# A change to a kernel

A Trainium2 kernel in raw Bass. Each change is traced through the code before it is run; then its result is given, and at the end why.

## The inputs

From the reference program:

~~~python
D_MODEL = 1024
BATCH = 1
SEQ = 256
DEPTH = 1
CONV_CH = 512
CONV_WIDTH = 31
N_HEADS = 8
HEAD_DIM = 64
ATTN_W = N_HEADS * HEAD_DIM
MOBA_BLOCK = 256
MOBA_TOPK = 3
Q_CHUNK = 128
N_EXPERTS = 32
TOP_K = 4
D_FF = D_MODEL
SWIGLU_LIMIT = 7.0
SWIGLU_ALPHA = 1.702
MOE_ROWS = 256
N_IN = 2 * CONV_CH + 3 * ATTN_W + 2 * D_MODEL
EPS = 1e-6
kernel_name = "hybrid_conformer_moba_moe_block"
_drawn_inputs = setup_inputs
def setup_inputs(seed: int = 0) -> dict:
    key = jax.random.key(seed)
    ks = jax.random.split(key, 20)
    L, D, C, A, E, F = DEPTH, D_MODEL, CONV_CH, ATTN_W, N_EXPERTS, D_FF
    n = jax.random.normal
    f32 = jnp.float32
    return {
        "x": n(ks[0], (BATCH, SEQ, D), f32),
        "norm1_g": 1.0 + 0.01 * n(ks[1], (L, D), f32),
        "w_in": n(ks[2], (L, D, N_IN), f32) * D ** -0.5,
        "b_gates": 0.01 * n(ks[3], (L, 2 * D), f32),
        "conv_dw": n(ks[4], (L, CONV_WIDTH, C), f32) * CONV_WIDTH ** -0.5,
        "conv_dw_b": 0.01 * n(ks[5], (L, C), f32),
        "conv_ln_g": 1.0 + 0.01 * n(ks[6], (L, C), f32),
        "conv_ln_b": 0.01 * n(ks[7], (L, C), f32),
        "w_conv_out": n(ks[8], (L, C, D), f32) * C ** -0.5,
        "q_norm_g": 1.0 + 0.01 * n(ks[9], (L, HEAD_DIM), f32),
        "k_norm_g": 1.0 + 0.01 * n(ks[10], (L, HEAD_DIM), f32),
        "w_attn_out": n(ks[11], (L, A, D), f32) * A ** -0.5,
        "w_out": n(ks[12], (L, D, D), f32) * D ** -0.5,
        "norm2_g": 1.0 + 0.01 * n(ks[13], (L, D), f32),
        "w_router": n(ks[14], (L, D, E), f32) * D ** -0.5,
        "b_router": 0.01 * n(ks[15], (L, E), f32),
        "w_up_gate": n(ks[16], (L, E, D, 2 * F), f32) * D ** -0.5,
        "b_up_gate": 0.01 * n(ks[17], (L, E, 2 * F), f32),
        "w_down": n(ks[18], (L, E, F, D), f32) * F ** -0.5,
        "b_down": 0.01 * n(ks[19], (L, E, D), f32),
    }
def setup_inputs(seed=0):
    import zlib
    import numpy as np
    out = dict(_drawn_inputs(seed))
    spreads = {}
    factors = {'norm1_g': 2.987,
     'b_gates': 8.0,
     'conv_dw_b': 8.72,
     'conv_ln_g': 68.217,
     'conv_ln_b': 76.35,
     'q_norm_g': 22.674,
     'k_norm_g': 8.0,
     'b_router': 10.332,
     'b_up_gate': 25.768,
     'b_down': 95.153,
     'norm2_g': 12.052}
    for name, (base, spread) in spreads.items():
        noise = np.random.default_rng([zlib.crc32(name.encode()), seed]).standard_normal(out[name].shape)
        drawn = base * np.exp(spread * noise) if base else spread * noise
        out[name] = __import__('jax').numpy.asarray(drawn.astype(out[name].dtype))
    for name, factor in factors.items():
        out[name] = (out[name] * factor).astype(out[name].dtype)
    return out
~~~

## The kernel

This version passes the check below. Parts that the changes do not touch are left out, as marked.

~~~python
import concourse.bass as bass
from concourse import mybir
from contextlib import ExitStack
F32 = mybir.dt.float32
F32R = mybir.dt.float32r
I32 = mybir.dt.int32
U32 = mybir.dt.uint32
ALU = mybir.AluOpType
ACT = mybir.ActivationFunctionType
AX = mybir.AxisListType
P = 128
T = 256
MT = T // P
D = 1024
KD = D // P
# ... lines 16 to 23 left out
FF = 1024
# ... lines 25 to 31 left out
ITEMS = TOPK * T // SLOTS + E
# ... lines 33 to 37 left out
UPS = 2
DOWNS = 1
# ... lines 40 to 43 left out
def hybrid_block(nc, x, norm1_g, w_in, b_gates, conv_dw, conv_dw_b, conv_ln_g, conv_ln_b, w_conv_out,
# ... lines 45 to 47 left out
    with ctx:
        def sb(name, shape, dt=F32):
            return ctx.enter_context(nc.sbuf_tensor(name, shape, dt))
        def sem(name):
            return ctx.enter_context(nc.semaphore(name))
# ... lines 53 to 55 left out
        UP_EVEN, EVEN_AT = sb_placed("up_even", KD * 2 * FF)
# ... lines 57 to 67 left out
        def part(name, at, column, n):
            return nc.alloc_sbuf_tensor_at(name, [P, n], F32R, offset=at + 4 * column)
        w_lo = [part("w_lo0", E_AT, 0, 4096), part("w_lo1", DOWN_AT, 0, 4096), part("w_lo2", DOWN_AT, 4096, 4096)]
        w_hi = [part("w_hi0", EVEN_AT, 0, 4096), part("w_hi1", EVEN_AT, 4096, 4096)]
        u_r = [part(n, EVEN_AT, 8192 + 2048 * i, 2048)[:, :].rearrange("p (k t) -> p k t", k=KD)
               for i, n in enumerate(("u_hi", "u_lo"))]
        ao_r = [part(n, ODD_AT, 4096 + 1024 * i, 1024)[:, :].rearrange("p (k t) -> p k t", k=KC)
                for i, n in enumerate(("ao_hi", "ao_lo"))]
        cv_r = [part(n, ODD_DOWN_AT, 2048 + 1024 * i, 1024)[:, :].rearrange("p (k t) -> p k t", k=KC)
                for i, n in enumerate(("cv_hi", "cv_lo"))]
# ... lines 78 to 85 left out
        hp = tmp(8192, KC * (T + TAPS - 1), a=KC)
# ... lines 87 to 108 left out
        past = REG_R[0:E, 1024:1024 + ITEMS]
        ACT_A, ACT_B, ACT_C = [REG_M[:, 256 * i:256 * i + 256] for i in range(3)]
        actT = REG_R[:, 896:1152].rearrange("p (r s) -> p r s", r=KD)
        XT = REG_R[:, 0:KD * SLOTS].rearrange("p (k s) -> p k s", k=KD)
# ... lines 113 to 119 stand in the diff
        ident = sb("ident", [P, P])
        tri = REG_M[:, 768:768 + P]
        ones = REG_M[:, 896:896 + P]
        iota = sb("iota", [P, T + 1])
# ... lines 124 to 150 left out
        before = REG_M[0:E, 562:562 + E]
# ... lines 152 to 159 left out
        gslot = sb("gslot", [P, 1])
        bup = sb("bup", [P, 512])
        sel = sb("sel", [P, P])
        ys = sb("ys", [P, 2, 512], F32R)
        hotT = sb("hotT", [P, MT, P], F32R)
# ... lines 165 to 167 left out
        bank = [ctx.enter_context(nc.psum_tensor(f"bank{i}", [P, 512], F32)) for i in range(8)]
        UP, ROWS, GA, YB = bank[0:4]
        GT = ROWS[2 * E:4 * E, T:2 * T]
# ... lines 171 to 174 left out
        PARTS = bank[6:8]
        COUNTS = UP[0:E, 2 * E:2 * E + 1]
        MEAN_BANK, VAR_BANK = bank[4:6]
# ... lines 178 to 183 stand in the diff
        first_half_used = sem("first_half_used")
        g0_in = [sem(f"g0_in{c}") for c in range(4)]
        up_in = [[sem(f"up_in{a}_{c}") for c in range(UPS)] for a in range(2)]
        up_row = [sem(f"up_row{k}") for k in range(2)]
        last_up = [sem(f"last_up{c}") for c in range(UPK)]
        last_in = [sem(f"last_in{c}") for c in range(5)]
        down_in = [[sem(f"down_in{a}_{c}") for c in range(DOWNS)] for a in range(2)]
        pool_const, expert_const = sems("pool_const expert_const")
        act_step, dve_step, pool_step = sems("act_step dve_step pool_step")
        bank_full = [sem(f"bank_full{i}") for i in range(4)]
        bank_free = [sem(f"bank_free{i}") for i in range(4)]
        ssx, rstd_ready, rstd_row, u_ready, par_full, par_ready = sems("ssx rstd_ready rstd_row u_ready par_full par_ready")
        w_hi_ready, w_lo_ready, u_hi_ready, u_lo_ready = sems("w_hi_ready w_lo_ready u_hi_ready u_lo_ready")
        mix_hi, mix_lo, cv_hi, cv_lo, o_hi = sems("mix_hi mix_lo cv_hi cv_lo o_hi")
        q_copied, qk_std, rqk_ready, qk_scaled, qkT_full, qkT_ready = sems("q_copied qk_std rqk_ready qk_scaled qkT_full qkT_ready")
        s_full, nmx_ready, exp_done, rsm_ready = sems("s_full nmx_ready exp_done rsm_ready")
        p_scaled, t_full, t_read, pv_done, o_read = sems("p_scaled t_full t_read pv_done o_read")
        a_ready, cv_done, csum_ready, norm_ready, cT_ready = sems("a_ready cv_done csum_ready norm_ready cT_ready")
        slopes_set, mean_full, var_full, conv_std, conv_rstd, rstd_full = sems("slopes_set mean_full var_full conv_std conv_rstd rstd_full")
        gates_ready, mix_ready, out_half = sems("gates_ready mix_ready out_half")
        std2, rstd2, v0_ready, expg, tab_ready = sems("std2 rstd2 v0_ready expg tab_ready")
        parts_full, parts_copied, logits_second, counts_full, counts_read = sems("parts_full parts_copied logits_second counts_full counts_read")
        gate_ready, wide_ready, cum_ready = sems("gate_ready wide_ready cum_ready")
        gt_full, gt_copied, turn_copied, lead_ready, order_ready = sems("gt_full gt_copied turn_copied lead_ready order_ready")
        hot_built, rest_built, sel_ready, gathered, rows_turned = sems("hot_built rest_built sel_ready gathered rows_turned")
        xt_ready, scattered_left, scattered, hotT_full, hotT_ready = sems("xt_ready scattered_left scattered hotT_full hotT_ready")
        up_done = [sem(f"up_done{c}") for c in range(UPS)]
# ... lines 211 to 217 stand in the diff
        ATT_W, CONV_W, OUT_W = GROUPS, GROUPS + 1, GROUPS + 2
        watt = w_attn_out.rearrange("(k p) n -> p k n", p=P)
        wconv = w_conv_out.rearrange("(k p) n -> p k n", p=P)
        wout = w_out.rearrange("(k p) n -> p k n", p=P)
        def half_source(i, b):
            ks, ns = slice(4 * b, 4 * b + 4), slice(512 * b, 512 * b + 512)
            if i < GROUPS:
                return win[:, ks, 512 * i:512 * i + 512]
# ... lines 226 to 277 left out
        def _(sp):
            for m in range(MT):
                sp.dma_start(hx[:, m, :], x[m * P:(m + 1) * P, :]).then_inc(x_in[m], 16)
            def up_part(a, c, n):
                return (UP_EVEN, UP_ODD)[a][:, n * c:n * c + n]
# ... lines 283 to 288 left out
            def load_up_rows(a, first, end, e):
                n = 2 * FF
                sp.dma_start((UP_EVEN, UP_ODD)[a][:, n * first:n * end],
                             w_up_gate[e, :, :].rearrange("(p k) n -> p (k n)", k=KD)[:, n * first:n * end]
                             ).then_inc(up_in[a][first // UPK], 16)
            def load_down(a, first, end, e):
                n = 2 * D
                sp.dma_start((DOWN_EVEN, DOWN_ODD)[a][:, n * first:n * end],
                             w_down[e, :, :].rearrange("(p r) n -> p (r n)", r=KD)[:, n * first:n * end]
# ... lines 298 to 302 left out
            def load_parameters():
# ... lines 304 to 308 left out
                for r, src in ((16, conv_dw_b), (20, conv_ln_g), (24, conv_ln_b)):
                    sp.dma_start(rows[r:r + 4, :], src.rearrange("(r c) -> r c", c=P)).then_inc(par_in, 16)
                sp.dma_start(g2c[:], norm2_g.rearrange("(p k) -> p k", k=KD)).then_inc(par_in, 16)
                sp.dma_start(brt[:], b_router.partition_broadcast(P)).then_inc(small_in, 16)
# ... lines 313 to 319 stand in the diff
            load_parameters()
            used(sp, 0)
            load_down(1, 2, 4, 1)
            load_up(0, 3, 0)
# ... lines 324 to 364 left out
            def fetch_up(a, e, items):
                n = UPK * 2 * FF
                for c in range(UPS):
                    sp.wait_ge(up_done[c], items)
                    sp.dma_start(up_part(a, c, n), w_up_gate[bass.ds(e, 1), :, :].rearrange("e (p k) n -> p (e k n)", k=KD)[:, n * c:n * c + n]
                                 ).then_inc(up_in[a][c], 16)
            def fetch_up_sooner(a, e, items):
                n = 2 * FF
                for first, end, c, done in ((0, 1, 0, up_row[0]), (1, 2, 0, up_row[1]), (2, 4, 0, up_done[0]),
                                            (4, 6, 1, up_done[1]), (6, 8, 1, up_done[1])):
                    sp.wait_ge(done, items)
# ... lines 376 to 378 left out
            def fetch_down(a, e, items):
                n = DOWNK * D
                for c in range(DOWNS):
                    sp.wait_ge(down_done[c], items)
                    sp.dma_start(down_part(a, c, n), w_down[bass.ds(e, 1), :, :].rearrange("e (p r) n -> p (e r n)", r=KD)[:, n * c:n * c + n]
                                 ).then_inc(down_in[a][c], 16)
            def fetch_last_up(a, e, items):
                n = 2 * FF
                src = w_up_gate[bass.ds(e, 1), :, :].rearrange("e (p k) n -> p (e k n)", k=KD)
                sp.wait_ge(up_done[0], items)
                sp.dma_start(up_part(a, 0, UPK * n), src[:, 0:UPK * n]).then_inc(up_in[a][0], 16)
                sp.wait_ge(up_done[1], items)
                for c in range(UPK):
                    sp.dma_start(up_part(a, UPK + c, n), src[:, n * (UPK + c):n * (UPK + c + 1)]).then_inc(last_up[c], 16)
            def fetch_last_down(a, e, items):
                n = 2 * D
                sp.wait_ge(down_done[DOWNS - 1], items)
# ... lines 396 to 402 left out
            def fetch(t, a, down, up=fetch_up):
                items = items_before(t - 1)
# ... lines 405 to 425 left out
        def _(pool):
# ... lines 427 to 433 left out
            nc.gpsimd.iota(iota[:], [[1, T + 1]], base=0, channel_multiplier=0,
# ... lines 435 to 437 left out
            nc.gpsimd.iota(dist[:, P:3 * P], [[-1, T]], base=P, channel_multiplier=1,
# ... lines 439 to 442 left out
            nc.gpsimd.affine_select(out=dist[:, P:3 * P], in_=dist[:, P:3 * P], compare_op=ALU.is_ge, fill=FAR,
                                    base=P, pattern=[[-1, T]], channel_multiplier=1).then_inc(pool_const, 1)
# ... lines 445 to 463 left out
        def _(act):
# ... lines 465 to 472 left out
            for m in range(MT):
                act.wait_ge(x_in[m], 16)
                step(nc.scalar.activation(junk, hx[:, m, :], ACT.Square, accum_out=st[:, m:m + 1]))
# ... lines 476 to 483 stand in the diff
                    half_used(act, i - 2, b)
                hi, _, w = w_split(i, b)
                nc.scalar.activation(hi, w, ACT.Identity).then_inc(w_hi_ready, 1)
            weights_high(0, 1)
            for half in range(2):
                act.wait_ge(u_ready, half + 1)
                ks = slice(4 * half, 4 * half + 4)
                nc.scalar.activation(u_r[0][:, ks, :], uT[:, ks, :], ACT.Identity).then_inc(u_hi_ready, 1)
# ... lines 492 to 494 left out
            nc.scalar.activation(aT[:, 2:4, :], bank[(U_G + 1) % 4][:].rearrange("p (a b) -> p a b", a=2),
                                 ACT.Identity).then_inc(bank_free[(U_G + 1) % 4], 1)
# ... lines 497 to 505 left out
            for i, t in enumerate((qn, kn)):
                for m in range(MT):
                    u = U_G + 4 + 2 * i + m
                    full(act, u)
                    nc.scalar.activation(t[:, m, :], bank[u % 4][:], ACT.Identity).then_inc(q_copied, 1)
# ... lines 511 to 518 left out
            nc.scalar.activation(rqk[:], ssqk[:], ACT.Sqrt, bias=epst[:], scale=1.0 / HD).then_inc(qk_std, 1)
            for m in range(MT):
                u = U_G + 8 + m
                full(act, u)
                nc.scalar.activation(vv[:, m, :], bank[u % 4][:], ACT.Identity).then_inc(bank_free[u % 4], 1)
# ... lines 524 to 531 left out
            for i in range(16):
                if i == 1:
                    act.wait_ge(par_ready, 4)
                    for j in range(4):
                        t, m = divmod(j, 2)
                        act.wait_ge(qkT_full, j + 1)
                        nc.scalar.activation((qT, kT)[t][:, :, m * P:(m + 1) * P], bank[4 + j][:].rearrange("p (a b) -> p a b", a=4),
                                             ACT.Identity, scale=(qg, kg)[t]).then_inc(qkT_ready, 1)
# ... lines 540 to 548 left out
                if 0 <= h < HEADS:
                    act.wait_ge(rsm_ready, h + 1)
                    s = sc[h % 3]
                    nc.scalar.activation(s[:, 0:P], s[:, 0:P], ACT.Identity, scale=rsm[:, h % 2, 0:1]).then_inc(p_scaled, 1)
                    nc.scalar.activation(s[:, P:3 * P], s[:, P:3 * P], ACT.Identity, scale=rsm[:, h % 2, 1:2]).then_inc(p_scaled, 1)
                h = i - EXPS - 2
                if 0 <= h < HEADS:
# ... lines 556 to 558 left out
                    nc.scalar.activation(pT[h % 2], T_BANK[:, 0:384].rearrange("p (a b) -> p a b", a=3),
                                         ACT.Identity).then_inc(t_read, 1)
                c, odd = divmod(i - EXPS - 4, 2)
                if 0 <= c < KC and not odd:
                    act.wait_ge(pv_done, 2 * c + 2)
                    nc.scalar.activation(ao_r[0][:, c, :], O_BANK[:, 0:T], ACT.Identity).then_inc(o_hi, 1)
# ... lines 565 to 579 left out
            nc.scalar.activation(st[:, 8:10], VAR_BANK[:, 0:MT], ACT.Sqrt, bias=epst[:], scale=1.0 / CC).then_inc(conv_std, 1)
            for c in range(KC):
                if c % 2 == 0:
                    act.wait_ge(norm_ready, c // 2 + 1)
                nc.scalar.activation(cv[:, c, :], xc[:, c, :], ACT.Silu, bias=lnb[:, c:c + 1], scale=lng[:, c:c + 1]).then_inc(cT_ready, 1)
            for b in range(2):
                act.wait_ge(cT_ready, 2 * b + 2)
                nc.scalar.activation(cv_r[0][:, 2 * b:2 * b + 2, :], cv[:, 2 * b:2 * b + 2, :], ACT.Identity).then_inc(cv_hi, 1)
# ... lines 588 to 591 left out
            for b in range(4):
# ... lines 593 to 595 left out
                nc.scalar.activation(u_r[0][:, 2 * b:2 * b + 2, :], mixT[:, 2 * b:2 * b + 2, :], ACT.Identity).then_inc(mix_hi, 1)
# ... lines 597 to 603 left out
            step(nc.scalar.activation(st[:, 20:22], st[:, 22:24], ACT.Identity, bias=epst[:], scale=1.0 / D))
            for m in range(MT):
                freed(act, U_OUT + 2 + m)
                step(nc.scalar.activation(junk2[:, 512:1024], hx[:, m, 512:1024], ACT.Square, accum_out=st[:, 12 + m:13 + m]))
                nc.scalar.activation(st[:, 14 + m:15 + m], st[:, 12 + m:13 + m], ACT.Sqrt, bias=st[:, 20 + m:21 + m], scale=1.0 / D).then_inc(std2, 1)
# ... lines 609 to 614 left out
                nc.scalar.activation(ev[:, m, :], lg[:, m, 0:E], ACT.Exp, bias=st[:, 16 + m:17 + m]).then_inc(expg, 1)
            act.wait_ge(gt_full, 1)
            nc.scalar.activation(gT[:], GT, ACT.Identity).then_inc(gt_copied, 1)
            act.wait_ge(cum_ready, 1)
            for half in range(2):
                act.dma_start(bdown[half * E:(half + 1) * E, :], b_down[:, 512 * half:512 * half + 512]).then_inc(bdown_in, 16)
            items = act.value_load(cum[0:1, E:E + 1], min_val=1, max_val=ITEMS - 1)
            def sigmoid(count):
                act.wait_ge(clip_ready, count)
                nc.scalar.activation(ACT_B, ACT_A, ACT.Sigmoid, scale=ALPHA).then_inc(sigm_ready, 1)
                act.wait_ge(hotT_ready, count + 1)
                act.wait_ge(scattered, count)
            with act.Fori(0, items - 1) as n:
                sigmoid(n + 1)
                for half, done in enumerate((down_left, down_done[DOWNS - 1])):
                    act.wait_ge(done, n + 1)
# ... lines 631 to 640 stand in the diff
                act.wait_ge(out_first, half + 1)
                act.dma_start(out[0:P, 512 * half:512 * half + 512], outs[:, 0, 512 * half:512 * half + 512]).then_inc(out_sem, 16)
        @block.vector
        def _(dve):
            steps = [0]
            def done(ins):
# ... lines 647 to 649 left out
            def step(ins):
                dve.wait_ge(dve_step, done(ins))
            nc.vector.memset(hotT[:].bitcast(F32), 0.0).then_inc(hotT_ready, 1)
            nc.vector.memset(ys[:].bitcast(F32), 0.0).then_inc(y_ready, 2)
            dve.wait_ge(g1_in, 16)
            for b in range(4):
                u = U_XT + b
                full(dve, u)
                for k in (2 * b, 2 * b + 1):
                    ins = nc.vector.tensor_scalar(xg[:, k, :], bank[u % 4][:, k % 2 * T:(k % 2 + 1) * T], g1c[:, k:k + 1], None, ALU.mult)
# ... lines 660 to 666 left out
            for half in range(2):
                ks = slice(4 * half, 4 * half + 4)
                nc.vector.tensor_tensor(uT[:, ks, :], xg[:, ks, :], RSTD_BANK[:, 0:T].unsqueeze(1).to_broadcast([P, 4, T]),
                                        ALU.mult).then_inc(u_ready, 1)
            step(nc.vector.tensor_copy(rstd_c, RSTD_BANK[:, 0:T]))
            def weights_low(i, b):
                hi, lo, w = w_split(i, b)
                dve.wait_ge(w_hi_ready, 2 * i + b)
                nc.vector.tensor_tensor(lo, w, hi.bitcast(F32), ALU.subtract).then_inc(w_lo_ready, 1)
            weights_low(0, 1)
            for half in range(2):
                dve.wait_ge(u_ready, half + 1)
                dve.wait_ge(u_hi_ready, half + 1)
                ks = slice(4 * half, 4 * half + 4)
                nc.vector.tensor_tensor(u_r[1][:, ks, :], uT[:, ks, :], u_r[0][:, ks, :].bitcast(F32), ALU.subtract).then_inc(u_lo_ready, 1)
            full(dve, U_G)
            nc.vector.tensor_tensor(aT[:, 0:2, :], bank[U_G % 4][:].rearrange("p (a b) -> p a b", a=2),
                                    rstd_c.unsqueeze(1).to_broadcast([P, 2, T]), ALU.mult).then_inc(bank_free[U_G % 4], 1)
# ... lines 685 to 690 left out
            nc.vector.tensor_scalar(par[:, 28:29], PAR_BANK[:, 28:29], HD ** -0.5, None, ALU.mult).then_inc(par_ready, 1)
# ... lines 692 to 709 left out
            for b in range(2):
                for u in (U_G + b, U_G + 2 + b):
                    freed(dve, u)
                nc.vector.tensor_tensor(hp[:, 2 * b:2 * b + 2, TAPS - 1:], aT[:, 2 * b:2 * b + 2, :],
                                        sq[:, 2 * b:2 * b + 2, :], ALU.mult).then_inc(a_ready, 1)
# ... lines 715 to 732 left out
            nc.vector.tensor_tensor(rqk[:, 0:MT * HEADS], rqk[:, 0:MT * HEADS], steep[:], ALU.mult).then_inc(rqk_ready, 1)
            dve.wait_ge(rqk_ready, 2)
            dve.wait_ge(q_copied, 4)
            for i, t in enumerate((qn, kn)):
                v = t.rearrange("p m (h d) -> p (m h) d", d=HD)
                f = rqk[:, i * 16:i * 16 + 16].unsqueeze(2).to_broadcast([P, 16, HD])
                nc.vector.tensor_tensor(v, v, f, ALU.mult).then_inc(qk_scaled, 1)
# ... lines 740 to 743 left out
            def attention_low(c):
                dve.wait_ge(o_hi, c + 1)
                nc.vector.tensor_tensor(ao_r[1][:, c, :], O_BANK[:, 0:T], ao_r[0][:, c, :].bitcast(F32), ALU.subtract).then_inc(o_read, 1)
# ... lines 747 to 792 left out
            for b in range(2):
                nc.vector.tensor_tensor(conv_half(xc, b), conv_half(xc, b), VAR_BANK[:, T:2 * T].unsqueeze(1).to_broadcast([P, 2, T]),
                                        ALU.mult).then_inc(norm_ready, 1)
            weights_low(CONV_W, 0)
            def att_mix(b):
                u = U_ATT + b
                full(dve, u)
                nc.vector.tensor_tensor(mixT[:, 2 * b:2 * b + 2, :], bank[u % 4][:].rearrange("p (a b) -> p a b", a=2),
                                        gates[:, 8 + 2 * b:10 + 2 * b, :], ALU.mult).then_inc(bank_free[u % 4], 1)
            freed(dve, LAST_USE[GROUPS - 1])
            att_mix(0)
            for b in range(2):
                dve.wait_ge(cT_ready, 2 * b + 2)
                dve.wait_ge(cv_hi, b + 1)
                nc.vector.tensor_tensor(conv_half(cv_r[1], b), conv_half(cv, b), conv_half(cv_r[0], b).bitcast(F32), ALU.subtract).then_inc(cv_lo, 1)
# ... lines 808 to 811 left out
            def mix_add(b):
# ... lines 813 to 816 left out
                nc.vector.tensor_tensor(prod, bank[u % 4][:].rearrange("p (a b) -> p a b", a=2),
                                        gates[:, 2 * b:2 * b + 2, :], ALU.mult).then_inc(bank_free[u % 4], 1)
# ... lines 819 to 821 left out
            def mix_low(b):
                dve.wait_ge(mix_hi, b + 1)
                m = slice(2 * b, 2 * b + 2)
                nc.vector.tensor_tensor(u_r[1][:, m, :], mixT[:, m, :], u_r[0][:, m, :].bitcast(F32), ALU.subtract).then_inc(mix_lo, 1)
# ... lines 826 to 841 left out
            def build_hot(slot, e):
                for m in range(MT):
                    nc.vector.tensor_scalar(hot[:, m, :], slot, pos[:, m, e], st[:, 6 + m:7 + m], ALU.is_equal, ALU.mult).then_inc(hot_built, 1)
            def build_rest(slot, e):
                for m in range(MT):
# ... lines 847 to 849 left out
                    nc.vector.tensor_scalar(gcur[:, m:m + 1], gate[:, m, e], 1.0, None, ALU.mult).then_inc(rest_built, 1)
            def build_sel(e):
                nc.vector.tensor_scalar(sel[:], quarter_of[:], pick[:, e], None, ALU.mult).then_inc(sel_ready, 1)
# ... lines 853 to 861 left out
            for m in range(MT):
# ... lines 863 to 866 left out
                for b in range(2):
                    u = U_U2T + 2 * m + b
                    full(dve, u)
                    nc.vector.tensor_tensor(u2T[:, 4 * b:4 * b + 4, m * P:(m + 1) * P],
                                            bank[u % 4][:].rearrange("p (a b) -> p a b", a=4),
                                            g2c[:, 4 * b:4 * b + 4].unsqueeze(2).to_broadcast([P, 4, P]),
                                            ALU.mult).then_inc(bank_free[u % 4], 1)
# ... lines 874 to 891 left out
            nc.vector.tensor_scalar(st[:, 16:18], top[:, :, 0, 0], -1.0, None, ALU.mult).then_inc(v0_ready, 1)
            dve.wait_ge(counts_full, 1)
            dve.wait_ge(expert_const, 4)
            nc.vector.tensor_scalar(wide[:], COUNTS, float(WIDE), later[:], ALU.is_gt, ALU.mult).then_inc(wide_ready, 1)
# ... lines 896 to 902 left out
            nc.vector.scalar_tensor_tensor(pos[:], tb[:, 0:2 * E].rearrange("p (m e) -> p m e", m=MT), 1.0, msk[:],
                                           ALU.add, ALU.mult).then_inc(bank_free[U_TAB % 4], 1)
            full(dve, U_WIDE)
            w = bank[U_WIDE % 4][0:E, 0:1]
            step(nc.vector.scalar_tensor_tensor(key[:, 0:1], exp_col[:, 1:2], -2.0, w, ALU.add, ALU.subtract))
            step(nc.vector.tensor_scalar(key[:, 1:2], w, float(WIDE_EVERY), WIDE_FIRST + 0.5, ALU.mult, ALU.add))
            dve.wait_ge(wide_ready, 1)
            step(nc.vector.tensor_scalar(key[:, 2:3], key[:, 1:2], key[:, 0:1], wide[:], ALU.subtract, ALU.mult))
            nc.vector.tensor_tensor(key[:, 3:4], key[:, 2:3], key[:, 0:1], ALU.add).then_inc(bank_free[U_WIDE % 4], 1)
            freed(dve, U_TAB)
            build_hot(iota[:, 1:1 + SLOTS], slice(0, 1))
            dve.wait_ge(expg, 2 * MT)
            step(nc.vector.reciprocal(st[:, 18:20], st[:, 18:20]))
            for m in range(MT):
                nc.vector.scalar_tensor_tensor(gate[:, m, :], ev[:, m, :], st[:, 18 + m:19 + m], msk[:, m, :], ALU.mult, ALU.mult).then_inc(gate_ready, 1)
            freed(dve, U_WIDE)
            def rows_turn(n, rows):
                dve.wait_ge(gathered, n + 1)
                nc.vector.transpose(XT, rows[:, 0:256].rearrange("p (f k) -> p k f", k=KD)).then_inc(rows_turned, 1)
            def rows_scale(n):
                dve.wait_ge(rows_turned, n + 1)
                nc.vector.tensor_tensor(XT, XT, g2c[:].unsqueeze(2).to_broadcast([P, KD, SLOTS]), ALU.mult).then_inc(xt_ready, 1)
# ... lines 925 to 928 left out
            rows_turn(0, GA)
# ... lines 930 to 934 left out
            rows_scale(0)
# ... lines 936 to 938 left out
            done(nc.vector.tensor_copy(cum[0:1, T_FIRST:T_FIRST + E + 1], ib[0:1, 0:E + 1]))
            done(nc.vector.tensor_copy(cum[0:1, T_EXPERT:T_EXPERT + ITEMS], ib[0:1, 64:64 + ITEMS]))
            step(nc.vector.tensor_tensor(trow, iota[0:1, 0:ITEMS], ib[0:1, 128:128 + ITEMS], ALU.subtract))
# ... lines 942 to 944 left out
            def slot_of(n):
                j = dve.value_load(cum[0:1, bass.ds(n + T_TILE, 1)], min_val=0, max_val=MAX_TILES - 1)
                return iota[:, bass.ds(j * SLOTS + 1, SLOTS)]
            dve.wait_ge(gate_ready, MT)
            dve.wait_ge(cum_ready, 1)
            items = dve.value_load(cum[0:1, E:E + 1], min_val=1, max_val=ITEMS - 1)
            def tile(n, count):
                build_rest(slot_of(n), bass.ds(expert_of(n), 1))
                following = expert_of(n + 1)
                build_hot(slot_of(n + 1), bass.ds(following, 1))
                dve.wait_ge(up_done[0], count)
                build_sel(bass.ds(following, 1))
                dve.wait_ge(up_done[UPS - 1], count)
                nc.vector.tensor_scalar(ACT_A, UP[:, 0:256], LIMIT, None, ALU.min).then_inc(clip_ready, 1)
                nc.vector.tensor_scalar(ACT_C, UP[:, 256:512], LIMIT, -LIMIT, ALU.min, ALU.max).then_inc(lin_ready, 1)
                dve.wait_ge(lin_ready, count)
                dve.wait_ge(clip_ready, count)
                nc.vector.scalar_tensor_tensor(ACT_C, ACT_C, 1.0, ACT_A, ALU.add, ALU.mult).then_inc(moe_step, 1)
                dve.wait_ge(moe_step, count)
                dve.wait_ge(sigm_ready, count)
                nc.vector.tensor_tensor(ACT_A, ACT_C, ACT_B, ALU.mult).then_inc(act_ready, 1)
                dve.wait_ge(act_ready, count)
                nc.vector.transpose(actT, ACT_A.rearrange("p (f r) -> p r f", r=KD)).then_inc(actT_ready, 1)
                dve.wait_ge(hotT_full, count)
                nc.vector.tensor_copy(hotT[:], GA[:, 0:T].rearrange("p (m t) -> p m t", m=MT)).then_inc(hotT_copied, 1)
                nc.vector.tensor_copy(gslot[:], GA[:, T:T + 1]).then_inc(hotT_ready, 1)
                rows_turn(count, ROWS)
                rows_scale(count)
            with dve.Fori(0, items - 1) as n:
                tile(n, n + 1)
                dve.wait_ge(y_ready, 2 * n + 2)
                for half in range(2):
                    r = slice(half * 64, half * 64 + 64)
                    dve.wait_ge(y_high, 2 * n + half + 1)
# ... lines 979 to 984 stand in the diff
        @block.tensor
        def _(pe):
            mm = nc.tensor.matmul
# ... lines 988 to 994 left out
            pe.wait_ge(hotT_ready, 1)
            for j in range(WARM):
                mm(acc[j % 4][:, 0:T], hotT[:, 0, :], hotT[:].rearrange("p m t -> p (m t)"), start=True, stop=True)
            pe.wait_ge(pool_const, 1)
            for m in range(MT):
                pe.wait_ge(x_in[m], 16)
                for b in range(4):
                    for k in (2 * b, 2 * b + 1):
                        c = k % 2 * T + m * P
# ... lines 1004 to 1011 left out
            def product3(o, lhs, rhs, n, ks=None, before=None):
                for k in ks or range(n):
                    if before and k % 2 == 0:
                        before(k)
                    for i, (a, b) in enumerate(((0, 0), (0, 1), (1, 0))):
# ... lines 1017 to 1029 left out
            def first_group_bank(low):
# ... lines 1031 to 1035 left out
                for c in range(2):
                    ins = product3_by_part(bank[u % 4][:, c * T:(c + 1) * T], lambda a, k: w[a][:, k, (2 + c) * P:(3 + c) * P],
                                           lambda a, k: u_r[a][:, k, :], KD, low)
                ins.then_inc(bank_full[u % 4], 1)
            def channel_group_bank(i, b, before=None):
                split(i, b)
                w = w_whole(i)
                u = group_use(i, b)
                claim(u)
                for c in range(2):
                    ch = 2 * b + c
                    ins = product3(bank[u % 4][:, c * T:(c + 1) * T], lambda a, k: w[a][:, k, ch * P:(ch + 1) * P],
                                   lambda a, k: u_r[a][:, k, :], KD, before=before if c == 0 else None)
                ins.then_inc(bank_full[u % 4], 1)
            claim(U_G)
            for c in range(2):
                for k in range(KD):
                    if c == 0 and k % 2 == 0:
                        freed(pe, U_XT + k // 2)
                        pe.wait_ge(g0_in[k // 2], 16)
                    ins = mm(bank[U_G % 4][:, c * T:(c + 1) * T], w_whole(0)[2][:, k, c * P:(c + 1) * P], xg[:, k, :],
                             start=(k == 0), stop=(k == KD - 1))
                    if c == 0 and k == 3:
                        rstd_broadcast()
# ... lines 1060 to 1071 stand in the diff
                        ins = mm(o, lhs(x, k), rhs(y, k), start=(clear and k == 0 and i == 0),
                                 stop=(b == 1 and k == KD // 2 - 1 and i == 2), skip_group_check=True)
                return ins
            def token_group(i, base):
# ... lines 1076 to 1088 left out
            def channel_group(i, after):
                for b in range(2):
                    split(i, b)
                    w = w_half(i, b)
                    for c in range(KC):
# ... lines 1094 to 1096 left out
                        ins = half_products(bank[u % 4][:, c % 2 * T:(c % 2 + 1) * T], lambda a, k: w[a][:, k, c * P:(c + 1) * P],
# ... lines 1098 to 1104 left out
            def out_product(i, m, first, end, before=None):
                b = first // (KD // 2)
                w = w_half(i, b)
                u = U_OUT + 2 * (i - OUT_W) + m
                if first == 0:
                    claim(u)
                for k in range(first - 4 * b, end - 4 * b):
# ... lines 1112 to 1123 left out
            def scores(c):
# ... lines 1125 to 1131 left out
                for i, (r, _) in enumerate(pair):
                    mm(S_BANKS[i][:, P:3 * P], qT[r, c, P:T], kT[r, c, :], start=True, stop=True).then_inc(s_full, 1)
# ... lines 1134 to 1140 left out
            def attend(c):
# ... lines 1142 to 1150 left out
                for i, r in enumerate(pair):
                    mm(O_BANK[r, P:T], v[i][1], pT[i][:, 2, :], start=False, stop=True).then_inc(pv_done, 1)
# ... lines 1153 to 1189 left out
            def conv_mean():
                pe.wait_ge(nmx_ready, 2 * HEADS)
                pe.wait_ge(csum_ready, 1)
                mm(MEAN_BANK[:, 0:T], ones[:], csum, start=True, stop=True).then_inc(mean_full, 1)
# ... lines 1194 to 1252 left out
            pe.wait_ge(y_ready, 2)
            pe.wait_ge(hotT_ready, 1)
# ... lines 1255 to 1317 left out
            def scatter(n):
                for half, done in enumerate((scattered_left, scattered)):
                    pe.wait_ge(y_ready, 2 * n + 1 + half)
                    for m in range(MT):
                        ins = mm(acc[2 * m + half][:], hotT[:, m, :], ys[:, half, :], start=False, stop=False, skip_group_check=True)
                    ins.then_inc(done, 1)
# ... lines 1324 to 1329 left out
            def tile(n, a, pair, first=False, last=False):
                if last:
                    pe.wait_ge(clip_ready, n)
                    pe.wait_ge(lin_ready, n)
                    bias(n)
                pe.wait_ge(xt_ready, n + 1)
                for k in range(KD):
                    if last and k >= UPK:
                        pe.wait_ge(last_up[k - UPK], 16)
                    elif k % UPK == 0:
                        pe.wait_ge(up_in[a][k // UPK], up_landed(a, k // UPK, pair, first))
# ... lines 1341 to 1343 left out
                    if k % UPK == UPK - 1:
                        ins.then_inc(up_done[k // UPK], 1)
                    elif first and k < 2:
                        ins.then_inc(up_row[k], 1)
                pe.wait_ge(hotT_ready, n + 1)
# ... lines 1349 to 1353 left out
                mm(GA[:, T:T + 1], hotg[:, 1, :], gcur[:, 1:2], start=False, stop=True).then_inc(hotT_full, 1)
# ... lines 1355 to 1358 left out
                def next_bias():
                    pe.wait_ge(clip_ready, n + 1)
                    pe.wait_ge(lin_ready, n + 1)
# ... lines 1362 to 1368 left out
                for r, half in order:
# ... lines 1370 to 1372 left out
                    ins = mm(YB[row:row + SLOTS, :], actT[:, r, :], down[a][:, r, half * 512:(half + 1) * 512],
                             start=(r < 2), stop=(r >= KD - 2), skip_group_check=True)
                    if (r, half) == (KD - 1, 0):
                        ins.then_inc(down_left, 1)
                ins.then_inc(down_done[DOWNS - 1], 1)
            def tiles_of(e, a, pair, last=False):
                first = pe.value_load(cum[0:1, bass.ds(e, 1)], min_val=0, max_val=ITEMS - 1)
                end = pe.value_load(cum[0:1, bass.ds(e + 1, 1)], min_val=1, max_val=ITEMS - 1)
                with pe.Fori(first, end) as n:
                    tile(n, a, pair, last=last)
            end = pe.alloc_register("first_end")
            with pe.Fori(0, end) as n:
                tile(n, 0, 0, first=True)
# ... lines 1386 to 1388 left out
            for j in range(4):
                mm(acc[j][:], ident[:], hx[:, j // 2, j % 2 * 512:(j % 2 + 1) * 512], start=False, stop=False, skip_group_check=True)
            pe.wait_ge(bdown_in, 32)
            for m in range(MT):
                for half in range(2):
                    r = slice(half * E, half * E + E)
                    mm(acc[2 * m + half][:], gT[r, m * P:(m + 1) * P], bdown[r, :], start=False, stop=False, skip_group_check=True)
            with pe.Fori(1, E // 2 - 1) as pair:
                for a in range(2):
                    tiles_of(pe.snap(2 * pair + a), a, pair)
            tiles_of(E - 2, 0, E // 2 - 1)
# ... lines 1400 to 1411 stand in the diff
def kernel(**inputs):
    import numpy as np
    import concourse.bacc as bacc
    from concourse.bass_utils import run_bass_kernel_spmd
# ... lines 1416 to 1422 left out
    result = nc.dram_tensor("out_0", (T, D), F32, kind="ExternalOutput").ap()
    hybrid_block(nc, *args, result)
    r = run_bass_kernel_spmd(nc, [arrays], core_ids=[0])
    return r.results[0]["out_0"].reshape(1, T, D)
~~~

## The check

Each version is built for the chip and then run in the instruction-level simulator with its race detector on. The run must end, and the outputs must be finite and agree with the reference within bounds. A version can fail by a data race, a semaphore race, a deadlock, NaN or inf, wrong values, a read of memory that it has not written, or a refusal by the build. The simulator fills memory that was never written with NaN and refuses most reads of bytes that still belong to an earlier tile.

## Change 1, to the kernel above

~~~diff
--- before.py
+++ after.py
@@ -113,7 +113,6 @@
         hot = REG_R[:, 512:512 + MT * SLOTS].rearrange("p (m s) -> p m s", m=MT)
         hotg = REG_R[:, 640:896].rearrange("p (m s) -> p m s", m=MT)
         outs = UP_EVEN[:, 0:2048].rearrange("p (m d) -> p m d", m=MT)
-        y_end = UP_EVEN[0:64, 2048:3072].rearrange("p (h d) -> p h d", h=2)
         bdown = REG_M[0:2 * E, 768:1280]
         gT = sb("gates_t", [2 * E, T])
         wr = REG_M[:, 0:KD * E].rearrange("p (k e) -> p k e", k=KD)
@@ -178,6 +177,7 @@
         acc = bank[4:8]
         def sems(names):
             return [sem(n) for n in names.split()]
+        g0_rest = sem("g0_rest")
         par_in, g1_in, small_in, bup_in, bdown_in, out_sem = sems("par_in g1_in small_in bup_in bdown_in out_sem")
         x_in = [sem(f"x_in{m}") for m in range(MT)]
         half_in = [[sem(f"half_in{s}_{b}") for b in range(2)] for s in range(2)]
@@ -211,7 +211,7 @@
         down_left = sem("down_left")
         down_done = [sem(f"down_done{c}") for c in range(DOWNS)]
         clip_ready, lin_ready, sigm_ready, act_ready, actT_ready = sems("clip_ready lin_ready sigm_ready act_ready actT_ready")
-        y_high, y_last, hotT_copied, y_ready, moe_step = sems("y_high y_last hotT_copied y_ready moe_step")
+        y_high, last_high, last_low, hotT_copied, y_ready, moe_step = sems("y_high last_high last_low hotT_copied y_ready moe_step")
         out_first, out_second = sems("out_first out_second")
         block = ctx.enter_context(nc.Block())
         win = w_in.rearrange("(p k) n -> p k n", k=KD)
@@ -313,7 +313,8 @@
                 sp.dma_start(wr[:], w_router.rearrange("(p k) n -> p k n", k=KD)).then_inc(small_in, 16)
             first = w_whole(0)[2]
             for c in range(4):
-                sp.dma_start(first[:, 2 * c:2 * c + 2, :], win[:, 2 * c:2 * c + 2, 0:512]).then_inc(g0_in[c], 16)
+                sp.dma_start(first[:, 2 * c:2 * c + 2, 0:256], win[:, 2 * c:2 * c + 2, 0:256]).then_inc(g0_in[c], 16)
+            sp.dma_start(first[:, :, 256:512], win[:, :, 256:512]).then_inc(g0_rest, 16)
             for i in (1, 2):
                 for b in range(2):
                     load_half(i, b)
@@ -476,8 +477,7 @@
             nc.scalar.activation(st[:, 2:4], st[:, 0:2], ACT.Sqrt, bias=epst[:], scale=1.0 / D).then_inc(ssx, 1)
             def weights_high(i, b):
                 if i == 0:
-                    for c in range(4):
-                        act.wait_ge(g0_in[c], 16)
+                    act.wait_ge(g0_rest, 16)
                 else:
                     arrived(act, i, b)
                 if 2 <= i < ATT_W:
@@ -631,10 +631,11 @@
                     r = slice(half * 64, half * 64 + 64)
                     nc.scalar.activation(ys[0:64, half, :], YB[r, :], ACT.Identity, scale=gslot[r, :]).then_inc(y_high, 1)
             sigmoid(items)
-            for half, done in enumerate((down_left, down_done[DOWNS - 1])):
-                act.wait_ge(done, items)
-                r = slice(half * 64, half * 64 + 64)
-                nc.scalar.activation(y_end[:, half, :], YB[r, :], ACT.Identity, scale=gslot[r, :]).then_inc(y_last, 1)
+            act.wait_ge(down_left, items)
+            nc.scalar.activation(ys[0:64, 0, :], YB[0:64, :], ACT.Identity, scale=gslot[0:64, :]).then_inc(last_high, 1)
+            act.wait_ge(down_done[DOWNS - 1], items)
+            for part in (slice(0, 256), slice(256, 512)):
+                nc.scalar.activation(ys[0:64, 1, part], YB[64:P, part], ACT.Identity, scale=gslot[64:P, :]).then_inc(last_high, 1)
             for half, done in enumerate((scattered_left, scattered)):
                 act.wait_ge(done, items + 1)
                 nc.scalar.activation(outs[:, 0, 512 * half:512 * half + 512], acc[half][:], ACT.Identity).then_inc(out_first, 1)
@@ -979,6 +980,10 @@
                     nc.vector.scalar_tensor_tensor(ys[64:P, half, :], YB[r, :], gslot[0:64, :], ys[0:64, half, :].bitcast(F32),
                                                    ALU.mult, ALU.subtract).then_inc(y_ready, 1)
             tile(items - 1, items)
+            for i, (half, part) in enumerate(((0, slice(0, 512)), (1, slice(0, 256)), (1, slice(256, 512)))):
+                dve.wait_ge(last_high, i + 1)
+                nc.vector.scalar_tensor_tensor(ys[64:P, half, part], YB[half * 64:half * 64 + 64, part], gslot[0:64, :],
+                                               ys[0:64, half, part].bitcast(F32), ALU.mult, ALU.subtract).then_inc(last_low, 1)
             for half, done in enumerate((scattered_left, scattered)):
                 dve.wait_ge(done, items + 1)
                 nc.vector.tensor_copy(outs[:, 1, 512 * half:512 * half + 512], acc[2 + half][:]).then_inc(out_second, 1)
@@ -1060,12 +1065,12 @@
             ins.then_inc(bank_full[U_G % 4], 1)
             first_group_bank(lambda k: pe.wait_ge(u_lo_ready, k // 4 + 1))
             channel_group_bank(1, 0, lambda k: split(1, k // 4))
-            channel_group_bank(1, 1)
             pe.wait_ge(par_in, 16 * 8)
             nc.tensor.transpose(PAR_BANK[:, 0:30], rows, ident[0:30, 0:30])
             for c in range(KC):
                 ins = nc.tensor.transpose(PAR_BANK[:, 64 + c * TAPS:64 + (c + 1) * TAPS], dwr[:, c * P:(c + 1) * P], ident[0:TAPS, 0:TAPS])
             ins.then_inc(par_full, 1)
+            channel_group_bank(1, 1)
             def half_products(o, lhs, rhs, b, clear, ks=range(KD // 2)):
                 for k in ks:
                     for i, (x, y) in enumerate(((0, 0), (0, 1), (1, 0))):
@@ -1400,12 +1405,15 @@
             tiles_of(E - 1, 1, E // 2 - 1, last=True)
             items = pe.value_load(cum[0:1, E:E + 1], min_val=1, max_val=ITEMS - 1)
             pe.wait_ge(hotT_ready, items + 1)
-            for half, done in enumerate((scattered_left, scattered)):
-                pe.wait_ge(y_last, half + 1)
+            pe.wait_ge(last_low, 1)
+            for m in range(MT):
+                ins = mm(acc[2 * m][:], hotT[:, m, :], ys[:, 0, :], start=False, stop=False, skip_group_check=True)
+            ins.then_inc(scattered_left, 1)
+            for i, part in enumerate((slice(0, 256), slice(256, 512))):
+                pe.wait_ge(last_low, i + 2)
                 for m in range(MT):
-                    ins = mm(acc[2 * m + half][:], hotT[0:64, m, :].bitcast(F32), y_end[:, half, :],
-                             start=False, stop=False, skip_group_check=True)
-                ins.then_inc(done, 1)
+                    ins = mm(acc[2 * m + 1][:, part], hotT[:, m, :], ys[:, 1, part], start=False, stop=False, skip_group_check=True)
+            ins.then_inc(scattered, 1)
 _INS = ["x", "norm1_g", "w_in", "b_gates", "conv_dw", "conv_dw_b", "conv_ln_g", "conv_ln_b", "w_conv_out",
         "q_norm_g", "k_norm_g", "w_attn_out", "w_out", "norm2_g", "w_router", "b_router",
         "w_up_gate", "b_up_gate", "w_down", "b_down"]
~~~

### Trace

1. The diff, hunk by hunk.
- `y_end`, a view in `UP_EVEN`, is removed.
- `g0_rest` is added; `y_last` becomes `last_high` and `last_low`.
- SP: each of the four first-group loads is cut to columns 0:256 on `g0_in[c]`, and one load of columns 256:512 follows on `g0_rest`.
- ACT: `weights_high(0, ...)` waits `g0_rest` instead of the four `g0_in`.
- ACT: the last item goes to `ys[0:64]` in three pieces, counted by `last_high`.
- DVE: three new low-part writes to `ys[64:P]`, counted by `last_low`.
- PE: the `PAR_BANK` transposes go before `channel_group_bank(1, 1)`.
- PE: the last scatter reads `ys` and the full `hotT`, and the right half is cut in columns 0:256 and 256:512.

2. First-group loads. Does every reader have its bytes? PE's first bank runs `w_whole(0)[2][:, k, c * P:(c + 1) * P]` for c = 0, 1, so columns 0:256, and `pe.wait_ge(g0_in[k // 2], 16)` stands before each pair of k in the c = 0 pass. All four quarters are waited before c = 1. These columns are covered.

3. ACT's `weights_high(0, 1)` now waits only for columns 256:512. What does `w_split(0, 1)` return? That definition is left out. The users of what it splits are printed: `first_group_bank` takes `w[a][:, k, (2 + c) * P:(3 + c) * P]`, columns 256:512 over all KD, and `weights_low` counts one `w_hi_ready` for group 0 (2*0+1 = 1, then 2 for group 1). Columns 0:256 are multiplied unsplit. A split of only columns 256:512 fits all of this, and those are exactly what `g0_rest` covers. DVE reads the same source after `w_hi_ready` 1, hence after `g0_rest` too. The printed lines show no fault.

4. Transposes moved. Can PE now wait forever on `par_in` at 128? SP issues the first group, `load_half` for groups 1 and 2, then `load_parameters()`, and only after that `used(sp, 0)`. The printed order puts no PE-dependent wait ahead of the parameters. DVE and ACT producers for group (1, 1) lose no increment; `par_full` merely comes sooner. `PAR_BANK` is declared in a left-out line. Was its earlier content read out? If it shares the bank of `RSTD_BANK`, DVE's last reads there (the `uT` products and the `rstd_c` step) precede `u_lo_ready` 2, and `first_group_bank` waits for that before the transposes. It closes as far as printed.

5. Last item, the `ys` write. Take items = 40. `scatter(n)` waits `y_ready` 2n+1 and 2n+2, with 2 given by the initial memset, so tile 39 scatters item 38. `sigmoid(40)` waits `scattered` 40 and `hotT_ready` 41. Hence PE has finished reading both halves of `ys` before ACT overwrites `ys[0:64]`, and `gslot` is written. DVE's earlier reads of the high rows precede `y_ready`, which PE waited for before that scatter. Order holds.

6. DVE's low writes. `dve.wait_ge(last_high, 1)` follows ACT's waits, so the old `ys[64:P]` is free as well, and `gslot` is ordered through ACT. Operands: `YB` is the only PSUM tensor, and `gslot[0:64]` and `ys[0:64]` start in the same quadrant, the same form as in the loop. Legal.

7. PE's last scatter. `last_low` 1 releases the left half; 2 and 3 release columns 0:256 and 256:512. Each low increment follows the matching high increment, so rows 0:127 of `ys` are complete. `hotT` with all 128 rows is what `scatter` uses. `scattered_left` and `scattered` gain one each, reaching 41, which ACT and DVE await as items + 1. Matmuls use start=False into `acc`, so they accumulate. ACT may read `acc[0]` and DVE `acc[2]` while PE writes `acc[1]` and `acc[3]`: different banks. The counts agree.

8. `YB` itself, by engine and quadrant. It is one bank, [P, 512] fp32 = 2 KiB per partition. Rows 0:64 are quadrants 0 and 1, rows 64:128 quadrants 2 and 3. First piece: ACT reads rows 0:64 after `down_left`, while PE may write rows 64:128: disjoint quadrants. DVE's i = 0 reads rows 0:64 after `last_high` 1; ACT's next reads are rows 64:128. Disjoint again.

9. Second and third pieces. ACT issues `YB[64:P, part]` for 0:256, then at once for 256:512, with no wait between. DVE's i = 1 needs `last_high` 2, given by the first of these, and then reads `YB[64:128, 0:256]`. Does anything order that read against ACT's `YB[64:P, 256:512]`? ACT waits for nothing from DVE, since `last_low` is waited on by PE only. DVE waits for `last_high` 3 only at i = 2. So ACT's read of columns 256:512 and DVE's read of columns 0:256 are unordered in bank `YB`, quadrants 2 and 3.

10. Do disjoint columns or two reads excuse it? The Trainium skill's "PSUM — Partial Sum Buffer" page states that ScalarE and VectorE on one bank and quadrant at once collide, read against read included, even at disjoint columns, and that the colliding reads return wrong data. The bytes are disjoint and only read, so a plain byte-overlap test would not object; the bank rule does.

11. Was this already present in the loop? There ACT writes `y_high` per 64-row half, and DVE at half 0 reads rows 0:64 while ACT reads rows 64:128. Only different quadrants run together; at half 1 ACT's read is complete before `y_high` lets DVE in. The column cut is what creates the overlap. If DVE is not still on its 512-column first piece, the wake-up on `last_high` 2 falls right as ACT begins columns 256:512.

12. Weighing. Loads, counts, `ys` reuse and the transposes close on printed lines. The remaining fault is the pair of unordered ACT and DVE reads of `YB` rows 64:128, a PSUM bank conflict. The forecast is that the check reports it as a race; the doubt is whether read against read at separate columns is reported, and if not the values come out right.

Verdict before the run: it fails with a data race (chance of passing: 40 in 100).

### Result

The version failed with a data race.

~~~text
PsumBankConflict: PSUM bank conflict (core 0): DVE READ(bank3) and the earlier Activation READ(bank3) both use PSUM bank 3, partitions 64-95, and nothing orders them: the earlier instruction is Activation instruction #302 and engine DVE is only synchronized with Activation instructions through #301.
Prior Instruction I-861 : ACT Activation out=[dt.float32r@ys_set+768:[[1024, 64], [1, 256]]] in=[dt.float32@bank3_set+33024:[[512, 64], [1, 256]], 0, dt.float32@gslot_set+64:[[1, 64], [1, 1]], 0] func=ActivationFunctionType.Identity  update:S[last_high]++1
Current Instruction I-1740 : DVE TensorScalarPtr wait:S[last_high]>=2 out=[dt.float32r@ys_set+66048:[[1024, 64], [1, 256]]] in=[dt.float32@bank3_set+32768:[[512, 64], [1, 256]], dt.float32@gslot_set:[[1, 64], [1, 1]], dt.float32@ys_set+512:[[1024, 64], [1, 256]]] op0=AluOpType.mult reverse0=False op1=AluOpType.subtract reverse1=False apply_transpose=False is_tensor_scalar_addr=False is_scalar_tensor_tensor=True is_tensor_tensor_scan=False negate_second_output=False  update:S[last_low]++1
~~~

## Trying a fix

Step 9 found it: Activation #302 reads bank3+33024, which is `YB` row 64, column 256; DVE's read at +32768 waits only for `last_high` 2, given by #301. Making DVE wait for 3 orders it after both right-half reads and keeps every column cut.

~~~diff
--- before.py
+++ after.py
@@ -982,5 +982,5 @@
             tile(items - 1, items)
             for i, (half, part) in enumerate(((0, slice(0, 512)), (1, slice(0, 256)), (1, slice(256, 512)))):
-                dve.wait_ge(last_high, i + 1)
+                dve.wait_ge(last_high, 2 * half + 1)
                 nc.vector.scalar_tensor_tensor(ys[64:P, half, part], YB[half * 64:half * 64 + 64, part], gslot[0:64, :],
                                                ys[0:64, half, part].bitcast(F32), ALU.mult, ALU.subtract).then_inc(last_low, 1)
~~~

The waits become 1, 3 and 3, so both DVE reads of `YB` rows 64:128 follow ACT's last read there. The left piece still overlaps only other quadrants. ACT gives all three increments without waiting for DVE, so no cycle arises, and `last_low` still reaches 1, 2 and 3 for PE. The remaining risk lies in the final scatter, the output copies and the values, which the stopped run may not have reached; their printed counts and banks agree. Chance of passing: 91 in 100.

The patched version passed the check.

The pass confirms that waits of 1, 3 and 3 on `last_high` close the conflict and that the checked outputs agree; nothing was run on a chip. The patch cures the fault. It gives up the overlap of DVE's columns 0:256 with ACT's columns 256:512, while the cut between DVE and PE stays. Another place would do: an ACT wait for `last_low` 2 before its third piece. That place was not run.

## Why change 1 failed

The deciding rule is on the Trainium skill's "PSUM — Partial Sum Buffer" page: two engines in one bank and quadrant at once collide, reads against reads and disjoint columns included. Before the change, the loop handed over whole 64-row halves, so ACT and DVE met only in different quadrants. A chip would be exposed: such reads mostly return wrong data. Whether the two overlap in time there was not measured.

The trace in hindsight. The trace's forecast was right. Steps 9 and 10 decided it and hold. The doubt in step 12, whether read against read is reported, is settled by the message. Step 11 holds for the loop. Recounted: items = 40 gives `sigmoid(40)` waits of 40 on `scattered` and 41 on `hotT_ready`, and a final `scattered` of 41; `w_hi_ready` 1 for group 0 is right. Step 3 rested on the left-out `w_split`, and step 4 on the left-out declaration of `PAR_BANK`, so step 12 claims too much when it says that the loads and the transposes close on printed lines. The patched version keeps both hunks and passed, which supports them, though no run tested either alone.

To carry over. When a hand-off between two of TensorE, ScalarE and VectorE on one PSUM tile is cut finer, check that any two pieces, one on each engine, which nothing orders fall in different banks or 32-partition quadrants. A cut by columns inside one bank and quadrant does not separate them, even if both only read.
